# A change to a kernel

A Trainium2 kernel in raw Bass. Each change is traced through the code before it is run; then its result is given, and at the end why.

## The inputs

From the reference program:

~~~python
D_MODEL = 1024
BATCH = 1
SEQ = 256
DEPTH = 2
N_EVEN = (DEPTH + 1) // 2
N_ODD = DEPTH // 2
MEM_LEN = 256
NORM_EPS = 1e-6
MLA_HEADS = 8
MLA_NOPE = 64
MLA_ROPE = 32
MLA_QK = MLA_NOPE + MLA_ROPE
MLA_V = 64
MLA_Q_RANK = 384
MLA_KV_RANK = 256
ROPE_BASE = 10000.0
Q_BLOCK = 128
RW_HEADS = 8
RW_HEAD = 64
RW_DIM = RW_HEADS * RW_HEAD
RW_DECAY_LORA = 64
RW_AAA_LORA = 64
RW_GATE_LORA = 128
RW_LN_EPS = 64e-5
MLA_IN = MLA_Q_RANK + MLA_KV_RANK + MLA_ROPE
RW_IN = 3 * RW_DIM + RW_DECAY_LORA + RW_AAA_LORA + RW_GATE_LORA
EVEN_IN = MLA_IN + RW_IN
EVEN_MIX = MLA_HEADS * MLA_V + RW_DIM
SSM_INNER = 2 * D_MODEL
SSM_HEAD = 64
SSM_HEADS = SSM_INNER // SSM_HEAD
SSM_GROUPS = 4
SSM_STATE = 128
SSM_CONV = 4
SSM_CHUNK = 256
SSM_CONV_DIM = SSM_INNER + 2 * SSM_GROUPS * SSM_STATE
ODD_IN = SSM_INNER + SSM_CONV_DIM + SSM_HEADS
X_HEADS = 4
X_HEAD = 128
X_DIM = X_HEADS * X_HEAD
FFN_HIDDEN = -((-8 * D_MODEL) // (3 * 256)) * 256
EPS = 1e-6
CONV_WIDTH = 4
LRU_BLOCKS = 8
def setup_inputs(seed=0):
    out = dict(first_inputs(seed))
    for name, value in second_inputs(seed + 1).items():
        if name != "x":
            out[name + "_2"] = value
    return out
def setup_inputs(seed=0):
    import zlib
    import numpy as np
    out = dict(_drawn_inputs(seed))
    spreads = {}
    factors = {'mla_q_norm': 3.19,
     'mla_q_hnorm': 3.383,
     'mla_k_hnorm': 4.449,
     'xa_norm_x': 3.919,
     'xa_norm_mem': 2.769,
     'xa_q_hnorm': 3.499,
     'xa_k_hnorm': 3.944,
     'ln_mix_2': 2.69,
     'ln_ffn_2': 2.677,
     'e_lru_b_a_2': 8.0,
     'e_lru_b_i_2': 4.09,
     'e_q_norm_2': 8.0,
     'e_k_norm_2': 8.0,
     'e_sinks_2': 24.368,
     'o_out_norm_2': 21.594}
    for name, (base, spread) in spreads.items():
        noise = np.random.default_rng([zlib.crc32(name.encode()), seed]).standard_normal(out[name].shape)
        drawn = base * np.exp(spread * noise) if base else spread * noise
        out[name] = jnp.asarray(drawn.astype(out[name].dtype))
    for name, factor in factors.items():
        out[name] = (out[name] * factor).astype(out[name].dtype)
    return out
~~~

## The kernel

This version passes the check below. Parts that the changes do not touch are left out, as marked.

~~~python
from contextlib import ExitStack
import numpy as np
import concourse.bass as bass
from concourse import mybir
F32 = mybir.dt.float32
F32R = mybir.dt.float32r
I32 = mybir.dt.int32
U32 = mybir.dt.uint32
ALU = mybir.AluOpType
ACT = mybir.ActivationFunctionType
AX = mybir.AxisListType.X
P = 128
T = 256
TT = T // P
D = 1024
KD = D // P
EPS = 1e-6
NEG = -1e30
LEVELS = [2, 4, 8, 16, 32, 64]
BANKS = 8
BANK = 512
SLOTS = 4
SLOT = 4096
# ... lines 24 to 28 left out
def shape_constants():
# ... lines 30 to 33 left out
    parts = {}
# ... lines 35 to 56 left out
    at, where = 0, {}
# ... lines 58 to 69 left out
ROW_PARAMS = [
# ... lines 71 to 75 left out
    at, where = 0, {}
    for name, layer, n in table:
# ... lines 78 to 83 left out
def laid_out_params(inputs):
    cols = [np.asarray(inputs[name][layer]).reshape(-1, P).T for name, layer, _ in COLUMN_PARAMS]
    cols.append(np.asarray(inputs["o_router_2"][0]).reshape(KD, P, 8).transpose(1, 0, 2).reshape(P, KD * 8))
    rows = [np.asarray(inputs[name][layer]).reshape(1, -1) for name, layer, _ in ROW_PARAMS]
# ... lines 88 to 90 left out
        self.new_semaphore, self.engine, self.sem, self.count = new_semaphore, engine, None, 0
    def enter(self, stage):
        self.sem, self.count = self.new_semaphore(f"{stage}_{self.engine}_done"), 0
    def tick(self):
        self.count += 1
        return self.sem, 1
    def at(self):
        return self.sem, self.count
class Bank:
    def __init__(self, ap):
        self.ap, self.free = ap, None
class Slot:
    def __init__(self, ap, low, sem):
        self.ap, self.low, self.sem, self.loads, self.free, self.lent = ap, low, sem, 0, None, False
def build(nc, a, out, stages=None):
    with ExitStack() as ctx:
        def new_semaphore(name):
# ... lines 108 to 113 left out
        xT_sb = sb("xT", KD * T)
        memT_sb = sb("memT", KD * T)
        ring_base = nc.sbuf_base
        ring = sb("ring", SLOTS * SLOT)
        ring_low = nc.alloc_sbuf_tensor_at("ring_low", [P, SLOTS * SLOT], F32R, offset=ring_base)
        SMALL = -(-(COLUMNS + ROWS + TT) // 8) * 8
        small = sb("small_tensors", SMALL)
        params_landed = new_semaphore("params_landed"), 3 * 16
        def column_param(name, layer=0):
            at, n = COLUMN_AT[name, layer]
            return small[:, at:at + n]
        def row_param(name, layer=0):
            at, n = ROW_AT[name, layer]
# ... lines 127 to 130 left out
        psum = ctx.enter_context(nc.psum_tensor("banks", [P, BANKS * BANK], F32))
        h = h_sb[:].rearrange("p (t d) -> p t d", t=TT)
        xT = xT_sb[:].rearrange("p (k t) -> p k t", t=T)
# ... lines 134 to 141 left out
        memT = memT_sb[:].rearrange("p (k t) -> p k t", t=T)
# ... lines 143 to 145 left out
        ident = const("ident")
        banks = [Bank(psum[:, b * BANK:(b + 1) * BANK]) for b in range(BANKS)]
        turn = [0]
        def take_bank():
            turn[0] += 1
            return banks[(turn[0] - 1) % BANKS]
        part_turn = {}
        def take_bank_of(n, first):
            part_turn[first] = part_turn.get(first, -1) + 1
# ... lines 155 to 160 stand in the diff
            top[0] += cols
            assert top[0] <= ARENA, top[0]
            return ap if dt == F32 else ap.bitcast(dt)
        def split_room(name, cols):
# ... lines 165 to 167 left out
            assert top[0] <= ARENA, top[0]
# ... lines 169 to 174 left out
        def room3(n, m):
            return room(n * m).rearrange("p (n m) -> p n m", m=m)
        V, S, M, G = (Lane(new_semaphore, n) for n in ("vector", "scalar", "tensor", "gpsimd"))
        block = ctx.enter_context(nc.Block())
        waited = {}
        def unseen(eng, *marks):
            for m in marks:
                if isinstance(m, list):
                    yield from unseen(eng, *m)
                elif m is not None and m[1] > waited.get((eng.engine, m[0].name), 0):
# ... lines 185 to 191 left out
            def _(dve):
                for due in unseen(dve, before):
                    dve.wait_ge(*due)
            @block.scalar
            def _(act):
                for due in unseen(act, before):
                    act.wait_ge(*due)
            @block.tensor
            def _(pe):
                for due in unseen(pe, before):
                    pe.wait_ge(*due)
            @block.gpsimd
            def _(pool):
                for due in unseen(pool, before):
                    pool.wait_ge(*due)
            top[0] = keep
        class Params:
            def __init__(self, stage, by_sync=False):
                self.sem, self.loads, self.by_sync = new_semaphore(f"{stage}_params_landed"), 0, by_sync
            def load(self, dst, src):
                self.loads += 1
                if self.by_sync:
                    @block.sync
                    def _(sp):
                        sp.dma_start(dst, src, allow_slow_non_contiguous=True).then_inc(self.sem, 16)
                    return dst
                @block.gpsimd
                def _(pool):
                    pool.dma_start(dst, src, allow_slow_non_contiguous=True).then_inc(self.sem, 16)
                return dst
            def rows(self, src, n):
# ... lines 223 to 225 left out
        def take_slot():
# ... lines 227 to 230 left out
        def load_weights(src, shape3):
            slot = take_slot()
# ... lines 233 to 236 left out
            def _(sp):
                for due in unseen(sp, slot.free):
                    sp.wait_ge(*due)
                sp.dma_start(view, src.rearrange("(k p) n -> p k n", p=shape3[0])).then_inc(slot.sem, 16)
            slot.loads += 1
            return slot, view, low, (slot.sem, 16 * slot.loads)
        def transpose_tiles(src, n_k, ready, dst, gain=None, gain_ready=None):
            marks = []
            for k0 in range(0, n_k, 2):
# ... lines 246 to 256 left out
                turned = M.at()
                if gain is None:
                    @block.scalar
                    def _(act):
                        act.wait_ge(*turned)
                        act.copy(dst[:, k0:k0 + len(ks), :],
                                 bank.ap[:, 0:len(ks) * T].rearrange("p (k t) -> p k t", t=T)).then_inc(*S.tick())
                    bank.free = S.at()
                else:
                    @block.vector
                    def _(dve):
                        for due in unseen(dve, gain_ready):
                            dve.wait_ge(*due)
                        dve.wait_ge(*turned)
# ... lines 271 to 275 left out
        def transpose_split(src, n_k, ready, high, low, gain, gain_ready):
            for k0 in range(0, n_k, 2):
# ... lines 278 to 288 left out
                turned = M.at()
                part = lambda k: bank.ap[:, (k - k0) * T:(k - k0 + 1) * T]
                @block.scalar
                def _(act):
                    for due in unseen(act, gain_ready):
                        act.wait_ge(*due)
                    act.wait_ge(*turned)
# ... lines 296 to 317 left out
            def _(pool):
                for due in unseen(pool, ready):
                    pool.wait_ge(*due)
                pool.tensor_tensor(x, x, const("minus_half")[:, 0:n], ALU.pow).then_inc(*G.tick())
            return G.at()
        def row_rstd(src, n, ready, eps=EPS):
# ... lines 324 to 335 left out
            def _(dve):
                dve.wait_ge(*summed)
                dve.tensor_scalar(rstd, rstd, 1.0 / n, eps, ALU.mult, ALU.add).then_inc(*V.tick())
            return rstd, reciprocal_root(rstd, TT, V.at())
        def norm_rows(src, n, ready, eps=EPS):
            rstd, have = row_rstd(src, n, ready, eps)
            scaled = room3(TT, n)
# ... lines 343 to 349 left out
        def norm_turned(src, n, ready, dst, gain, gain_ready):
            scaled, have = norm_rows(src, n, ready)
# ... lines 352 to 354 left out
        def project(lhs, n_k, w, n_cols, ready, take, first_col=0, rows=P, loaded=None):
            chunk = 512 if n_k <= 8 else 256
            for c0 in range(0, n_cols, chunk):
                n = min(chunk, n_cols - c0)
                if loaded is None:
                    slot, view, _, landed = load_weights(w[:, first_col + c0:first_col + c0 + n], (rows, n_k, n))
                else:
                    slot, view, _, landed = loaded
# ... lines 363 to 376 left out
        def split_piece(view, low_view, shape, landed, after=None):
# ... lines 378 to 382 left out
            def _(act):
                for due in unseen(act, landed, piece_free[at], after):
                    act.wait_ge(*due)
                act.copy(high, view).then_inc(*S.tick())
# ... lines 387 to 390 left out
                    def _(dve):
                        dve.wait_ge(*rounded)
                        dve.tensor_tensor(low_view, view, high.bitcast(F32), ALU.subtract).then_inc(*V.tick())
                    return V.at()
                @block.gpsimd
                def _(pool):
                    pool.wait_ge(*rounded)
                    pool.tensor_tensor(low_view, view, high.bitcast(F32), ALU.subtract).then_inc(*G.tick())
# ... lines 399 to 405 left out
        def project_parts(lhs, n_k, w, n_cols, ready, take, first_col=0, after=None, during={}):
            rows = P
# ... lines 408 to 414 left out
            def split_one(i):
                c0, n, k0, k1 = pieces[i]
# ... lines 417 to 422 left out
            for i, (c0, n, k0, k1) in enumerate(pieces):
# ... lines 424 to 426 left out
                slot, _, low, _ = slot_of_chunk[c0]
# ... lines 428 to 444 left out
        def project_few(w, first_col, n, ready, dst):
            slot, view, low, landed = load_weights(w[:, first_col:first_col + n], (P, KD, n))
# ... lines 447 to 460 left out
            def _(act):
                act.wait_ge(*have)
                act.copy(turned_sb[0:n, :], bank.ap[0:n, 0:T]).then_inc(*S.tick())
# ... lines 464 to 475 left out
            def _(dve):
                dve.wait_ge(*have)
                dve.tensor_copy(dst, bank2.ap[:, 0:TT * n].rearrange("p (t n) -> p t n", t=TT)).then_inc(*V.tick())
# ... lines 479 to 481 left out
        def copy_out(dst):
            def take(ps, mark, t, c0, n):
# ... lines 484 to 486 left out
                    def _(act):
                        act.wait_ge(*mark)
                        act.copy(dst[:, t, c0:c0 + n], ps).then_inc(*S.tick())
                    return S.at()
                @block.vector
                def _(dve):
                    dve.wait_ge(*mark)
                    dve.tensor_copy(dst[:, t, c0:c0 + n], ps).then_inc(*V.tick())
# ... lines 495 to 498 left out
            def _(dve):
                dve.wait_ge(*mark)
                dve.tensor_tensor(h[:, t, c0:c0 + n], h[:, t, c0:c0 + n], ps, ALU.add).then_inc(*V.tick())
            return V.at()
        def both():
            return [V.at(), S.at()]
# ... lines 505 to 516 left out
        def head_norm(x, n_heads, width, ready, gain, scratch):
# ... lines 518 to 540 left out
        def attention(q, k, v, heads, d, dv, scale, y, ready, mask=None, causal=False, sink=None):
# ... lines 542 to 545 left out
            def turn_qk(i):
# ... lines 547 to 557 left out
                turned = M.at()
                @block.scalar
                def _(act):
                    for due in unseen(act, turned, qk_used.get(i - 2)):
                        act.wait_ge(*due)
                    act.copy(qk[0:d, :], bank.ap[0:d, :]).then_inc(*S.tick())
                bank.free = S.at()
                copied[i] = S.at()
            def scores(i):
# ... lines 567 to 580 left out
                def _(dve):
# ... lines 582 to 586 left out
                    else:
                        dve.tensor_scalar(b["s"], bank.ap, scale, None, ALU.mult).then_inc(*V.tick())
# ... lines 589 to 607 left out
            def turn_weights(i):
# ... lines 609 to 629 left out
                turned = M.at()
                p_used[i] = M.at()
                @block.scalar
                def _(act):
                    for due in unseen(act, turned, pt_used.get(i - 2)):
                        act.wait_ge(*due)
                    act.copy(b["pt"], bank.ap).then_inc(*S.tick())
# ... lines 637 to 668 left out
        def invert(groups):
            r4 = lambda ap: ap.rearrange("p (g n) -> p g n", g=4)
            wide = lambda ap: ap.unsqueeze(1).to_broadcast([P, 4, P])
            for g in groups:
                @block.vector
                def _(dve):
# ... lines 675 to 679 left out
                    dve.tensor_tensor(r4(g["X"]), r4(g["X"]), wide(ident), ALU.add).then_inc(*V.tick())
                    dve.tensor_tensor(r4(g["XT"]), r4(g["XT"]), wide(ident), ALU.add).then_inc(*V.tick())
                g["N"].free = V.at()
                g["have"] = V.at()
            for n, s in enumerate(LEVELS):
                for g in groups:
# ... lines 686 to 702 left out
                    @block.scalar
                    def _(act):
                        for due in unseen(act, g.get("y_used")):
                            act.wait_ge(*due)
# ... lines 707 to 720 stand in the diff
                                pe.matmul(bz.ap[:, c], g["XT"][:, c], g["Y"][:, c], start=True, stop=True)
                            last = pe.matmul(bzt.ap[:, c], g["Y"][:, c], g["XT"][:, c], start=True, stop=True)
                        last.then_inc(*M.tick())
                    have = M.at()
                    g["y_used"] = M.at()
                    @block.vector
                    def _(dve):
                        dve.wait_ge(*have)
                        if not final:
                            dve.tensor_tensor(g["X"], g["X"], bz.ap, ALU.add).then_inc(*V.tick())
                        dve.tensor_tensor(g["XT"], g["XT"], bzt.ap, ALU.add).then_inc(*V.tick())
                    if not final:
                        bz.free = V.at()
                    bzt.free = V.at()
                    g["have"] = V.at()
        def mla_and_rwkv():
            QR, KVR, RO, NO, HD = 384, 256, 32, 64, 96
            H = 8
            RW = 512
            MI = QR + KVR + RO
            IN = MI + 3 * RW + 256
            g_in, g_q, g_kv = (column_param(n) for n in ("ev_norm", "mla_q_norm", "mla_kv_norm"))
# ... lines 743 to 745 left out
            proj = room3(TT, IN)
            y = room3(TT, D)
            keep = top[0]
            normed = norm_turned(h, D, None, x_parts, g_in, params_landed)
            project_parts(x_parts, KD, a["ev_w_in"][0], IN, normed, copy_out(proj))
            have = both()
            uq = load_weights(a["mla_w_uq"][0], (P, 3, H * HD))
            ukv = load_weights(a["mla_w_ukv"][0], (P, 2, H * 128))
            @block.vector
            def _(dve):
                dve.wait_ge(rest_sem, 16)
            @block.scalar
            def _(act):
                act.wait_ge(rest_sem, 16)
            @block.tensor
            def _(pe):
                pe.wait_ge(rest_sem, 16)
            @block.gpsimd
# ... lines 764 to 770 stand in the diff
            q = room3(TT, H * HD)
            kv = room3(TT, H * 128)
            k = room3(TT, H * HD)
            ang = room3(TT, 16)
# ... lines 775 to 778 left out
            def _(dve):
                dve.wait_ge(*params_landed)
# ... lines 781 to 805 left out
            def _(act):
                act.wait_ge(*reduced)
                for x in tables:
                    act.activation(x, x, ACT.Sin).then_inc(*S.tick())
# ... lines 810 to 827 stand in the diff
            @block.gpsimd
            def _(pool):
                for due in unseen(pool, kv_have):
                    pool.wait_ge(*due)
                for t in range(TT):
                    pool.tensor_copy(kh[t][:, :, 0:NO], kvh[t][:, :, 0:NO]).then_inc(*G.tick())
                    pool.tensor_copy(kh[t][:, :, NO:HD], proj[:, t, QR + KVR:MI].unsqueeze(1).to_broadcast([P, H, RO])
                                     ).then_inc(*G.tick())
            k_have = G.at()
            done_k = head_norm(flat(k), TT * H, HD, k_have, gh_k, scratch)
# ... lines 838 to 844 left out
            attention(lambda t, i: qh[t][:, i, :], lambda t, i: kh[t][:, i, :], lambda t, i: kvh[t][:, i, NO:128],
                      H, HD, 64, HD ** -0.5, lambda i: y[:, :, i * 64:(i + 1) * 64], rotated,
                      mask=const("causal"), causal=True)
            rwkv(proj[:, :, MI:IN], y[:, :, RW:2 * RW], keep, loaded)
# ... lines 849 to 864 stand in the diff
            names = ("rw_w0", "rw_a0", "rw_k_k", "rw_k_a", "rw_ln_g", "rw_ln_b")
# ... lines 866 to 874 stand in the diff
            shift_sem = new_semaphore("rwkv_shift_landed")
            EVEN = 113
            @block.vector
            def _(dve):
                for due in unseen(dve, slot.free):
                    dve.wait_ge(*due)
                dve.memset(prev[0:1, 0, :], 0.0).then_inc(*V.tick())
            zeroed = V.at()
            @block.sync
            def _(sp):
                for due in unseen(sp, have, slot.free):
                    sp.wait_ge(*due)
                sp.dma_start(prev[1:EVEN, :, :], p[0:EVEN - 1, :, :]).then_inc(shift_sem, 16)
# ... lines 888 to 894 stand in the diff
                        dve.wait_ge(*due)
                    dve.wait_ge(*par.landed())
                    dve.wait_ge(*zeroed)
                    dve.tensor_tensor(prev, prev, p, ALU.subtract).then_inc(*V.tick())
                    dve.wait_ge(*V.at())
# ... lines 900 to 907 stand in the diff
            enter("rwkv", keep)
            par, rows, r_k, w2a2, g2, dead_rows = loaded
            shifted = None
            decay, lr, gate, kk = (room3(TT, RW) for _ in range(4))
            base = top[0]
            r, k, v = (p[:, :, i * RW:(i + 1) * RW] for i in range(3))
            lora = p[:, :, 3 * RW:]
            @block.scalar
            def _(act):
                for due in unseen(act, shifted):
# ... lines 918 to 923 left out
            for j, w in enumerate(widths):
                bank = take_bank()
                @block.tensor
                def _(pe):
# ... lines 928 to 930 left out
                    for t in range(TT):
                        last = pe.transpose(bank.ap[0:w, t * P:(t + 1) * P], lora[:, t, j * 64:j * 64 + w], ident)
                    last.then_inc(*M.tick())
                turned = M.at()
                @block.vector
                def _(dve):
                    for due in unseen(dve, shifted):
                        dve.wait_ge(*due)
                    dve.wait_ge(*turned)
                    dve.tensor_copy(lT[0:w, j, :], bank.ap[0:w, 0:T]).then_inc(*V.tick())
                bank.free = V.at()
            turned = V.at()
            for j, (w, dst, bias) in enumerate(((64, decay, rows["rw_w0"]), (64, lr, rows["rw_a0"]), (128, gate, None))):
                wt = w2a2[j] if j < 2 else g2
                for t in range(TT):
                    bank = take_bank()
                    @block.tensor
                    def _(pe):
                        for due in unseen(pe, bank.free):
                            pe.wait_ge(*due)
                        pe.wait_ge(*turned)
                        pe.wait_ge(*par.landed())
# ... lines 953 to 964 left out
            def _(act):
                act.wait_ge(*have)
                act.activation(decay, decay, ACT.Sigmoid).then_inc(*S.tick())
                act.activation(lr, lr, ACT.Sigmoid).then_inc(*S.tick())
            sig = S.at()
            scratch = room3(TT, RW)
# ... lines 971 to 974 left out
            def _(dve):
                dve.wait_ge(*sig)
                dve.tensor_scalar(decay, decay, -float(np.exp(-0.5)), None, ALU.mult).then_inc(*V.tick())
                dve.tensor_tensor(kk, k, both_tiles(rows["rw_k_k"]), ALU.mult).then_inc(*V.tick())
                dve.wait_ge(*V.at())
                dve.tensor_tensor(scratch, kk, kk, ALU.mult).then_inc(*V.tick())
                dve.wait_ge(*V.at())
                dve.tensor_reduce(norm, by_head(scratch), AX, ALU.add).then_inc(*V.tick())
                dve.wait_ge(*V.at())
                dve.tensor_scalar(norm, norm, 1e-24, None, ALU.max).then_inc(*V.tick())
                dve.tensor_scalar(scratch, lr, 1.0, None, ALU.subtract).then_inc(*V.tick())
                dve.wait_ge(*V.at())
                dve.tensor_tensor(scratch, scratch, both_tiles(rows["rw_k_a"]), ALU.mult).then_inc(*V.tick())
                dve.wait_ge(*V.at())
                dve.scalar_tensor_tensor(out=k, in0=scratch, scalar=1.0, in1=k, op0=ALU.add, op1=ALU.mult).then_inc(*V.tick())
# ... lines 990 to 992 left out
            def _(dve):
                dve.wait_ge(*root)
                dve.tensor_tensor(by_head(kk), by_head(kk), norm.unsqueeze(2).to_broadcast([P, TT * H, N]),
                                  ALU.mult).then_inc(*V.tick())
            have_kk = V.at()
            up, down = room3(TT, RW), room3(TT, RW)
            for t in range(TT):
                bank = take_bank()
                @block.tensor
                def _(pe):
                    for due in unseen(pe, bank.free, log_decay):
                        pe.wait_ge(*due)
                    pe.matmul(bank.ap, const("upto_mid"), decay[:, t, :], start=True, stop=True).then_inc(*M.tick())
                have = M.at()
                @block.scalar
                def _(act):
                    act.wait_ge(*have)
                    act.activation(up[:, t, :], bank.ap, ACT.Exp).then_inc(*S.tick())
                    act.activation(down[:, t, :], bank.ap, ACT.Exp, scale=-1.0).then_inc(*S.tick())
                @block.vector
                def _(dve):
# ... lines 1014 to 1016 left out
                    dve.tensor_tensor(scratch[:, t, :], bank.ap, decay[:, t, :], ALU.subtract).then_inc(*V.tick())
# ... lines 1018 to 1020 left out
            def _(act):
                act.wait_ge(*excl)
                act.activation(scratch, scratch, ACT.Exp).then_inc(*S.tick())
# ... lines 1024 to 1037 left out
            def _(act):
                act.wait_ge(*have)
                act.activation(carry[0:N, :], bank.ap[0:N, 0:H], ACT.Exp).then_inc(*S.tick())
# ... lines 1041 to 1062 left out
            scaled = V.at()
# ... lines 1064 to 1073 left out
            scaled = V.at()
# ... lines 1075 to 1082 left out
            for t in range(TT):
                groups = []
                for g in range(2):
# ... lines 1086 to 1089 left out
                    for j, i in enumerate(heads):
# ... lines 1091 to 1099 left out
                        turned = M.at()
# ... lines 1101 to 1155 left out
                    def _(act):
                        act.wait_ge(*have)
                        act.copy(w["rhs"], bank.ap[:, 0:256]).then_inc(*S.tick())
# ... lines 1159 to 1172 left out
                    def _(act):
                        act.wait_ge(*have)
                        act.copy(w["sa"], bank.ap[:, 0:256]).then_inc(*S.tick())
# ... lines 1176 to 1200 left out
                    def _(act):
                        act.wait_ge(*have)
                        act.copy(y[:, t, hv], bank.ap[:, 0:256]).then_inc(*S.tick())
# ... lines 1204 to 1256 left out
        def project_turned(w, first_col, n_tiles, ready, take):
            behind = []
            for c0 in range(0, n_tiles, 4):
                slot, view, _, landed = load_weights(w[:, first_col + c0 * P:first_col + (c0 + 4) * P], (P, KD, 4 * P))
# ... lines 1261 to 1278 left out
        def project_turned_parts(w, first_col, n_tiles, ready, take):
            behind, split, parts_ready, loaded = [], {}, {}, {}
            def split_one(i):
                c0, j = i // 4 * 4, i % 4
# ... lines 1283 to 1289 left out
            for i in range(n_tiles):
                run_ahead(i, n_tiles, split_one, split, parts_ready)
                slot, _, low, _ = loaded[i // 4 * 4]
# ... lines 1293 to 1311 left out
        def conv_project(w, first_col, n_tiles, taps, bias, params_ready, ready, func, finish, turned_by=project_turned):
# ... lines 1313 to 1315 left out
            def take(i, ps, mark):
# ... lines 1317 to 1357 left out
            def _(act):
                act.wait_ge(*have)
                act.activation(e, e, ACT.Exp, scale=-1.0).then_inc(*S.tick())
            have = S.at()
            @block.vector
            def _(dve):
                dve.wait_ge(*have)
                dve.tensor_scalar(w, e, 1.0, None, ALU.add).then_inc(*V.tick())
            have = V.at()
            @block.scalar
            def _(act):
                act.wait_ge(*have)
                act.activation(lw, w, ACT.Ln).then_inc(*S.tick())
# ... lines 1371 to 1388 left out
        def mamba():
# ... lines 1390 to 1397 left out
            normed = norm_turned(h, D, None, x_parts, g_in, params_landed)
# ... lines 1399 to 1405 left out
            def finish(i, squash, done, free, keep_mark):
# ... lines 1407 to 1411 left out
                def turn():
# ... lines 1413 to 1420 left out
                    turned = M.at()
                    @block.scalar
                    def _(act):
                        act.wait_ge(*turned)
                        act.copy(x[:, :, i * P:(i + 1) * P], bank.ap[:, 0:T].rearrange("p (t n) -> p t n", t=TT)).then_inc(*S.tick())
# ... lines 1426 to 1437 left out
                def _(dve):
                    for due in unseen(dve, dt_have):
                        dve.wait_ge(*due)
                    dve.tensor_tensor(dt, dt, wide(dtb), ALU.add).then_inc(*V.tick())
                @block.scalar
                def _(act):
                    act.activation(alog, alog, ACT.Exp).then_inc(*S.tick())
# ... lines 1445 to 1471 left out
            scaled = G.at()
# ... lines 1473 to 1481 left out
            def _(act):
                for due in unseen(act, z_have):
                    act.wait_ge(*due)
                act.activation(z, z, ACT.Silu).then_inc(*S.tick())
# ... lines 1486 to 1497 left out
                def _(act):
                    act.wait_ge(*have)
                    act.copy(cb[g], bank.ap[:, 0:384]).then_inc(*S.tick())
# ... lines 1501 to 1531 left out
                def _(act):
                    act.wait_ge(*have)
                    act.activation(seg[b], seg[b], ACT.Exp).then_inc(*S.tick())
# ... lines 1535 to 1592 left out
            def _(dve):
                dve.wait_ge(*summed)
                dve.tensor_scalar(r, r, 1.0 / 512, EPS, ALU.mult, ALU.add).then_inc(*V.tick())
            root = reciprocal_root(r, TT * GR, V.at())
            @block.vector
            def _(dve):
                dve.wait_ge(*root)
                dve.tensor_tensor(y8, y8, r.unsqueeze(2).to_broadcast([P, TT * GR, 512]), ALU.mult).then_inc(*V.tick())
            have = V.at()
            yT = [in_three(nc.alloc_sbuf_tensor_at(f"mamba_y_{part}", [P, 16 * T], F32R, offset=arena_base + 4 * at))
                  for part, at in (("high", x_at), ("low", xdt_at))]
            turned = transpose_split(y, 16, have, *yT, g_out, None)
            project_parts(yT, 16, a["od_w_out"][0], D, turned, add_to_h, after=have)
        def cumulate(x, n, ready):
# ... lines 1607 to 1618 left out
            def _(dve):
                dve.wait_ge(*have)
                dve.tensor_copy(cum, bank.ap[:, 0:2 * n].rearrange("p (t n) -> p t n", t=TT)).then_inc(*V.tick())
# ... lines 1622 to 1625 left out
            def _(pe):
# ... lines 1627 to 1629 left out
                for t in range(TT):
                    last = pe.transpose(bank.ap[0:n, t * P:(t + 1) * P], cum[:, t, :], ident)
                last.then_inc(*M.tick())
            have = M.at()
            @block.vector
            def _(dve):
                dve.wait_ge(*have)
                dve.tensor_copy(cumT[0:n, :], bank.ap[0:n, 0:T]).then_inc(*V.tick())
            bank.free = V.at()
# ... lines 1639 to 1686 stand in the diff
            sg = [room(T) for _ in range(4)]
            hid = [room(T) for _ in range(4)]
            hh, hl = ([split_room(f"{stage}_hidden{j}_{part}", T) for j in range(4)] for part in ("high", "low"))
            xh, xl = (split_room(f"{stage}_x_{part}", KD * T).rearrange("p (k t) -> p k t", t=T)
                      for part in ("high", "low"))
            scaled, scaled_ready = norm_rows(h, D, None)
            normed = transpose_split(scaled, KD, scaled_ready, xh, xl, g, params_landed)
# ... lines 1694 to 1697 left out
            up_done, silu_done, product_done, hh_done, hl_done, down_done = (
                new_semaphore(f"{stage}_{n}_done") for n in ("up", "silu", "product", "hidden_high", "hidden_low", "down"))
            up_high, up_low, down_high, down_low = (
                new_semaphore(f"{stage}_{n}_done") for n in ("up_high", "up_low", "down_high", "down_low"))
# ... lines 1702 to 1704 left out
            wg, wu, wd = ([cut(u, *part) for u in units] for part in ((0, 2048, 256), (2048, 4096, 256), (4096, 6144, D)))
            gate_w, up_w, down_w = ([(cut(high[b], *part), cut(low[b], *part)) for b in range(2)]
                                    for part in ((0, 2048, 256), (2048, 4096, 256), (4096, 6144, D)))
            up_banks, acc = banks[0:4], banks[4:8]
            ring_before = [s.free for s in slots]
            banks_before = [b.free for b in banks]
            def run(body, eng):
                assert steps % 4 == 2
# ... lines 1713 to 1717 left out
            def _(sp):
                for due in unseen(sp, ring_before):
                    sp.wait_ge(*due)
                def up_columns(i, b):
                    c = i * (4 * P) + b * (2 * P)
                    if not (isinstance(i, int) and i == 0):
                        sp.wait_ge(up_done, i * 4 + (2 * b - 2))
                    sp.dma_start(wg[b], src("gate", c).rearrange("(k p) n -> p k n", p=P)).then_inc(up_landed[b], 16)
                    sp.dma_start(wu[b], src("up", c).rearrange("(k p) n -> p k n", p=P)).then_inc(up_landed[b], 16)
                def body(i, first, count):
                    for b in range(count // 2):
# ... lines 1729 to 1731 left out
                        if not first:
                            sp.wait_ge(down_done, i * 4 + (2 * b - 2))
                        sp.dma_start(wd[b], src("down", c).rearrange("(k p) n -> p k n", p=P)).then_inc(down_landed[b], 16)
# ... lines 1735 to 1737 left out
            def _(pe):
                for due in unseen(pe, normed, banks_before):
                    pe.wait_ge(*due)
                def up(i, first, j):
# ... lines 1742 to 1744 left out
                    ps = up_banks[j].ap
# ... lines 1746 to 1754 left out
                def down(i, j, start=False, stop=False):
# ... lines 1756 to 1759 left out
                    for t in range(TT):
                        for n in range(2):
                            rows, cols = slice(t * P, (t + 1) * P), slice(n * 512, (n + 1) * 512)
# ... lines 1763 to 1776 left out
            def _(act):
                def up_parts(i, b):
# ... lines 1779 to 1781 left out
                    for n in range(2):
                        c = slice(n * 2048, (n + 1) * 2048)
                        act.copy(high[b][:, c], units[b][:, c]).then_inc(up_high, 1)
                def body(i, first, count):
                    if first:
                        up_parts(0, 0)
                    for j in range(count):
# ... lines 1789 to 1796 left out
                        act.copy(hh[j], hid[j]).then_inc(hh_done, 1)
                        if j % 2 == 1:
                            act.wait_ge(down_landed[b], i * 16 + 16)
                            act.copy(high[b][:, 4096:6144], units[b][:, 4096:6144]).then_inc(down_high, 1)
# ... lines 1801 to 1838 left out
        def experts_by_tile():
# ... lines 1840 to 1854 left out
            rows = room3(TT, D)
# ... lines 1856 to 1858 left out
            def _(dve):
                dve.wait_ge(*have)
                for t in range(TT):
                    dve.tensor_scalar(rows[:, t, :], h[:, t, :], rstd[:, t:t + 1], None, ALU.mult).then_inc(*V.tick())
            normed = transpose_tiles(rows, KD, V.at(), xT, g_col, params_landed)
            @block.vector
            def _(dve):
                dve.wait_ge(*normed)
                dve.wait_ge(*par_row.landed())
                dve.tensor_tensor(rows, rows, g_row.unsqueeze(1).to_broadcast([P, TT, D]), ALU.mult).then_inc(*V.tick())
# ... lines 1869 to 1898 left out
            def _(act):
                act.wait_ge(*have)
                act.activation(w2, w2, ACT.Exp).then_inc(*S.tick())
# ... lines 1902 to 2004 left out
            SLOTS_HERE = 7
# ... lines 2006 to 2010 left out
            landed = [new_semaphore(f"moe_raw{s}_landed") for s in range(SLOTS_HERE)]
# ... lines 2012 to 2023 left out
            def _(sp):
                for due in unseen(sp, ring_before, before_moe):
                    sp.wait_ge(*due)
                def body(i, first):
                    e = sp.value_load(expert_row[0:1, bass.ds(i, 1)], min_val=0, max_val=E - 1)
                    for u in range(HALVES):
                        p, c = pieces[u // 2]
                        part, s = u % 2, u % SLOTS_HERE
# ... lines 2032 to 2046 left out
            def _(pe):
# ... lines 2048 to 2054 left out
                def combine_products(i):
                    pe.wait_ge(sems["y_done"], i + 1)
                    for n in range(4):
                        t, half = n // 2, n % 2
# ... lines 2059 to 2216 left out
        def lru_and_window():
# ... lines 2218 to 2222 left out
            gq, gk, sinks = (row_param(n) for n in ("e_q_norm_2", "e_k_norm_2", "e_sinks_2"))
# ... lines 2224 to 2226 left out
            def _(dve):
                dve.memset(blocks_a, 0.0).then_inc(*V.tick())
                dve.memset(blocks_i, 0.0).then_inc(*V.tick())
            zeroed = V.at()
            @block.gpsimd
            def _(pool):
                pool.wait_ge(*zeroed)
# ... lines 2234 to 2240 left out
            def _(dve):
                dve.wait_ge(*params_landed)
                dve.tensor_scalar(lam, lam, -1.0, None, ALU.mult).then_inc(*V.tick())
# ... lines 2244 to 2253 left out
            HK = H + KVH
# ... lines 2255 to 2269 left out
                def _(act):
                    act.wait_ge(*mark)
                    act.activation(gate[:, i, :], ps, ACT.Gelu_apprx_tanh).then_inc(*S.tick())
# ... lines 2273 to 2324 left out
            def _(act):
                act.wait_ge(*have)
                act.activation(root, root, ACT.Sqrt).then_inc(*S.tick())
# ... lines 2328 to 2345 left out
        def deltanet():
            H, N, W = 8, 128, 1024
# ... lines 2348 to 2372 left out
                    def _(act):
                        act.wait_ge(*turned)
                        act.copy(qkv[:, :, i * P:(i + 1) * P], bank.ap[:, 0:T].rearrange("p (t n) -> p t n", t=TT)).then_inc(*S.tick())
# ... lines 2376 to 2388 left out
                def _(dve):
                    for due in unseen(dve, small_have):
                        dve.wait_ge(*due)
                    dve.tensor_tensor(ld, gab[:, :, W:W + H], wide(dtb), ALU.add).then_inc(*V.tick())
# ... lines 2393 to 2411 left out
                def _(act):
                    act.wait_ge(*mark)
                    act.activation(gab[:, t, c0:c0 + n], ps, ACT.Silu).then_inc(*S.tick())
# ... lines 2415 to 2458 left out
            def _(act):
                act.wait_ge(*have)
                act.activation(grow, cum, ACT.Exp).then_inc(*S.tick())
                act.activation(to_end, to_end, ACT.Exp).then_inc(*S.tick())
# ... lines 2463 to 2476 left out
            def _(dve):
                dve.wait_ge(*have)
                dve.tensor_copy(cumT[0:H, :], bank.ap[0:H, 0:T]).then_inc(*V.tick())
                dve.tensor_copy(betaT[0:H, :], bank.ap[0:H, T:2 * T]).then_inc(*V.tick())
# ... lines 2481 to 2528 left out
                    def _(act):
                        act.wait_ge(*have)
                        act.activation(w["DT"], w["DT"], ACT.Exp).then_inc(*S.tick())
# ... lines 2532 to 2670 left out
            def _(dve):
                for due in unseen(dve, V.at(), gate_have):
                    dve.wait_ge(*due)
                dve.tensor_tensor(y, y, gab[:, :, 0:W], ALU.mult).then_inc(*V.tick())
# ... lines 2675 to 2682 left out
        def _(sp):
            sp.dma_start(h, a["x"][0].rearrange("(t p) d -> p t d", p=P)).then_inc(x_sem, 16)
            sp.dma_start(consts[:, CONSTANTS.shape[1] - 16:], a["constants"][:, CONSTANTS.shape[1] - 16:]).then_inc(const_sem, 16)
            sp.dma_start(consts[:, 0:FIRST], a["constants"][:, 0:FIRST]).then_inc(const_sem, 16)
# ... lines 2687 to 2695 left out
        def _(dve):
            dve.wait_ge(const_sem, 32)
            dve.wait_ge(x_sem, 16)
        @block.scalar
        def _(act):
            act.wait_ge(x_sem, 16)
        @block.tensor
        def _(pe):
            pe.wait_ge(const_sem, 32)
        @block.gpsimd
        def _(pool):
            pool.wait_ge(const_sem, 32)
# ... lines 2708 to 2735 left out
        last = [lane.at() for lane in (V, S, M, G) if lane.count]
# ... lines 2737 to 2747 left out
    columns, rows = laid_out_params(inputs)
# ... lines 2749 to 2758 left out
~~~

## The check

Each version is built for the chip and then run in the instruction-level simulator with its race detector on. The run must end, and the outputs must be finite and agree with the reference within bounds. A version can fail by a data race, a semaphore race, a deadlock, NaN or inf, wrong values, a read of memory that it has not written, or a refusal by the build. The simulator fills memory that was never written with NaN and refuses most reads of bytes that still belong to an earlier tile.

## Change 1, to the kernel above

~~~diff
--- before.py
+++ after.py
@@ -155,6 +155,8 @@
             return banks[first + part_turn[first] % n]
         slots = [Slot(ring[:, s * SLOT:(s + 1) * SLOT], ring_low[:, s * SLOT:(s + 1) * SLOT], new_semaphore(f"ring{s}_landed")) for s in range(SLOTS)]
         slot_turn = [0]
+        memory_slot = slots[SLOTS - 1]
+        memory_kv = memory_slot.ap.rearrange("p (l t n) -> p l t n", l=2, t=TT)
         top = [0]
         def room(cols, dt=F32):
             ap = arena[:, top[0]:top[0] + cols]
@@ -707,14 +709,14 @@
                         act.wait_ge(*have)
                         act.copy(g["Y"], bank.ap).then_inc(*S.tick())
                     bank.free = S.at()
-                    have = S.at()
+                    g["y_have"] = S.at()
+                final = n == len(LEVELS) - 1
+                for g in groups:
                     bz, bzt = take_bank(), take_bank()
-                    final = n == len(LEVELS) - 1
                     @block.tensor
                     def _(pe):
-                        for due in unseen(pe, bz.free, bzt.free):
+                        for due in unseen(pe, bz.free, bzt.free, g["y_have"]):
                             pe.wait_ge(*due)
-                        pe.wait_ge(*have)
                         for j in range(4):
                             c = slice(j * P, (j + 1) * P)
                             if not final:
@@ -764,7 +766,7 @@
             def _(pool):
                 pool.wait_ge(rest_sem, 16)
             top[0] = 14200
-            memory_once()
+            mem_ready = memory_once()
             top[0] = keep
             cqT = room(3 * T).rearrange("p (k t) -> p k t", t=T)
             ckvT = room(2 * T).rearrange("p (k t) -> p k t", t=T)
@@ -810,18 +812,24 @@
             rope_ready = S.at()
             before_norms = top[0]
             write_shift = rwkv_shift(proj[:, :, MI:IN], have)
-            loaded, mu, mu_slot = rwkv_load(have)
+            loaded, mu = rwkv_load(have, uq[0])
             top[0] = before_norms
-            n1 = norm_turned(proj[:, :, 0:QR], QR, have, cqT, g_q, params_landed)
-            write_shift(loaded[0], mu, mu_slot)
+            s1, s1_ready = norm_rows(proj[:, :, 0:QR], QR, have)
+            s2, s2_ready = norm_rows(proj[:, :, QR:QR + KVR], KVR, have)
+            n1 = transpose_tiles(s1, 3, s1_ready, cqT, g_q, params_landed)
+            n2 = transpose_tiles(s2, 2, s2_ready, ckvT, g_kv, params_landed)
+            shifted = write_shift(loaded[0], mu)
             project(cqT, 3, a["mla_w_uq"][0], H * HD, n1, copy_out(q), loaded=uq)
             q_have = both()
+            uq[0].free = [uq[0].free, shifted]
             scratch = room(TT * H * HD).rearrange("p (n m) -> p n m", m=HD)
             flat = lambda x: x.rearrange("p t (h n) -> p (t h) n", n=HD)
-            n2 = norm_turned(proj[:, :, QR:QR + KVR], KVR, have, ckvT, g_kv, params_landed)
             done_q = head_norm(flat(q), TT * H, HD, q_have, gh_q, scratch)
             project(ckvT, 2, a["mla_w_ukv"][0], H * 128, n2, copy_out(kv), loaded=ukv)
             kv_have = both()
+            for layer in range(2):
+                for half in range(2):
+                    memory_product(layer, half, mem_ready[layer], shifted)
             kvh = [kv[:, t, :].rearrange("p (h n) -> p h n", h=H) for t in range(TT)]
             qh = [q[:, t, :].rearrange("p (h n) -> p h n", h=H) for t in range(TT)]
             kh = [k[:, t, :].rearrange("p (h n) -> p h n", h=H) for t in range(TT)]
@@ -849,16 +857,14 @@
             y_have = both()
             turned = transpose_split(y, KD, y_have, *x_parts, None, None)
             project_parts(x_parts, KD, a["ev_w_out"][0], D, turned, add_to_h, after=y_have)
-        def rwkv_load(have):
+        def rwkv_load(have, shared):
             RW = 512
             par = Params("rwkv", by_sync=True)
-            slot = take_slot()
-            slot.lent = True
             @block.sync
             def _(sp):
-                for due in unseen(sp, have, slot.free):
+                for due in unseen(sp, have):
                     sp.wait_ge(*due)
-            mu = par.load(slot.ap[:, 0:3 * RW + 256], a["rw_mu"][0].partition_broadcast(P))
+            mu = par.load(shared.ap[:, SLOT - 3 * RW - 256:SLOT], a["rw_mu"][0].partition_broadcast(P))
             top[0] = ARENA - 3 * RW - 7 * RW
             w2a2 = [par.load(room(RW)[0:64, :], a[n][0]) for n in ("rw_w2", "rw_a2")]
             g2 = par.load(room(RW), a["rw_g2"][0])
@@ -866,9 +872,10 @@
             dead_rows = arena[:, top[0]:top[0] + 4 * RW]
             rows = {n: par.rows(a[n][0], RW) for n in names}
             r_k = par.rows(a["rw_r_k"][0].rearrange("h n -> (h n)"), RW)
-            return (par, rows, r_k, w2a2, g2, dead_rows), mu, slot
+            return (par, rows, r_k, w2a2, g2, dead_rows), mu
         def rwkv_shift(p, have):
             slot = take_slot()
+            assert slot is memory_slot
             slot.lent = True
             wide = p.shape[2]
             prev = slot.ap[:, 0:TT * wide].rearrange("p (t n) -> p t n", t=TT)
@@ -888,7 +895,7 @@
                 for t in range(TT):
                     sp.dma_start(prev[EVEN:P, t, :], p[EVEN - 1:P - 1, t, :]).then_inc(shift_sem, 16)
                 sp.dma_start(prev[0:1, 1, :], p[P - 1:P, 0, :]).then_inc(shift_sem, 16)
-            def write(par, mu, mu_slot):
+            def write(par, mu):
                 @block.vector
                 def _(dve):
                     for due in unseen(dve, (shift_sem, 64)):
@@ -900,8 +907,7 @@
                     dve.tensor_tensor(prev, prev, mu.unsqueeze(1).to_broadcast([P, TT, wide]), ALU.mult).then_inc(*V.tick())
                     dve.wait_ge(*V.at())
                     dve.tensor_tensor(p, p, prev, ALU.add).then_inc(*V.tick())
-                slot.free = mu_slot.free = V.at()
-                slot.lent = mu_slot.lent = False
+                return V.at()
             return write
         def rwkv(p, y, keep, loaded):
             RW, H, N = 512, 8, 64
@@ -1639,48 +1645,80 @@
             return {"ap": cumT, "ready": V.at()}, {"ap": cum, "ready": copied}
         def cross(layer):
             H, N = 4, 128
-            g_x, g_m = column_param("xa_norm_x", layer), column_param("xa_norm_mem", layer)
+            g_x = column_param("xa_norm_x", layer)
             gq, gk = row_param("xa_q_hnorm", layer), row_param("xa_k_hnorm", layer)
             enter(f"cross{layer}")
             q = room3(TT, H * N)
-            kv = room3(TT, 2 * H * N)
+            kv = memory_kv[:, layer]
             y = room3(TT, H * N)
             yT = room(4 * T).rearrange("p (k t) -> p k t", t=T)
-            mT = room(KD * T).rearrange("p (k t) -> p k t", t=T)
-            @block.vector
-            def _(dve):
-                dve.wait_ge(*params_landed)
-                for k in range(KD):
-                    dve.tensor_scalar(mT[:, k, :], memT[:, k, :], g_m[:, k:k + 1], None, ALU.mult).then_inc(*V.tick())
-            m_have = V.at()
-            scaled, scaled_ready = norm_rows(h, D, None)
-            project(mT, KD, a["xa_wkv"][layer], 2 * H * N, m_have, copy_out(kv))
-            kv_have = both()
-            normed = transpose_tiles(scaled, KD, scaled_ready, xT, g_x, params_landed)
-            project(xT, KD, a["xa_wq"][layer], H * N, normed, copy_out(q))
-            q_have = both()
+            normed = norm_turned(h, D, None, xT, g_x, params_landed)
             scratch = room(TT * H * N).rearrange("p (n m) -> p n m", m=N)
             parts = {}
             for t in range(TT):
                 kt = kv[:, t, 0:H * N].rearrange("p (h n) -> p h n", n=N)
-                parts[t] = head_norm(kt, H, N, [kv_have, V.at()], gk, scratch[:, 0:H, :])
+                parts[t] = head_norm(kt, H, N, [V.at()], gk, scratch[:, 0:H, :])
+            project(xT, KD, a["xa_wq"][layer], H * N, normed, copy_out(q))
+            q_have = both()
             q_done = head_norm(q.rearrange("p t (h n) -> p (t h) n", n=N), TT * H, N, [q_have, V.at()], gq, scratch)
             have = attention(lambda t, i: q[:, t, i * N:(i + 1) * N], lambda t, i: kv[:, t, i * N:(i + 1) * N],
                              lambda t, i: kv[:, t, (H + i) * N:(H + i + 1) * N], H, N, N, N ** -0.5,
                              lambda i: y[:, :, i * N:(i + 1) * N], [q_done, parts[1]])
             turned = transpose_tiles(y, 4, have, yT)
+            if layer == 1:
+                memory_slot.free, memory_slot.lent = [M.at(), V.at()], False
             project(yT, 4, a["xa_wo"][layer], D, turned, add_to_h)
         def memory_once():
             mem = room3(TT, D)
             par = Params("mem")
             par.load(mem, a["mem"][0].rearrange("(t p) d -> p t d", p=P))
             rstd, have = row_rstd(mem, D, par.landed())
+            gains = [column_param("xa_norm_mem", layer) for layer in range(2)]
             @block.vector
             def _(dve):
                 dve.wait_ge(*have)
                 for t in range(TT):
                     dve.tensor_scalar(mem[:, t, :], mem[:, t, :], rstd[:, t:t + 1], None, ALU.mult).then_inc(*V.tick())
-            return transpose_tiles(mem, KD, V.at(), memT)
+            scaled = V.at()
+            for k0 in range(0, KD, 2):
+                bank = take_bank()
+                @block.tensor
+                def _(pe):
+                    for due in unseen(pe, bank.free, scaled):
+                        pe.wait_ge(*due)
+                    for k in (k0, k0 + 1):
+                        for t in range(TT):
+                            at = (k - k0) * T + t * P
+                            last = pe.transpose(bank.ap[:, at:at + P], mem[:, t, k * P:(k + 1) * P], ident)
+                    last.then_inc(*M.tick())
+                turned = M.at()
+                part = lambda k: bank.ap[:, (k - k0) * T:(k - k0 + 1) * T]
+                @block.scalar
+                def _(act):
+                    for due in unseen(act, params_landed):
+                        act.wait_ge(*due)
+                    act.wait_ge(*turned)
+                    for k in (k0, k0 + 1):
+                        act.activation(xT[:, k, :], part(k), ACT.Identity, scale=gains[0][:, k:k + 1]).then_inc(*S.tick())
+                @block.vector
+                def _(dve):
+                    for due in unseen(dve, params_landed):
+                        dve.wait_ge(*due)
+                    dve.wait_ge(*turned)
+                    for k in (k0, k0 + 1):
+                        dve.tensor_scalar(memT[:, k, :], part(k), gains[1][:, k:k + 1], None, ALU.mult).then_inc(*V.tick())
+                bank.free = [V.at(), S.at()]
+            return S.at(), V.at()
+        def memory_product(layer, half, ready, after):
+            def take(ps, mark, t, c0, n):
+                @block.scalar
+                def _(act):
+                    for due in unseen(act, mark, after):
+                        act.wait_ge(*due)
+                    act.copy(memory_kv[:, layer, t, half * 512:(half + 1) * 512], ps).then_inc(*S.tick())
+                return S.at()
+            project((xT, memT)[layer], KD, a["xa_wkv"][layer], 512, ready, take, first_col=half * 512)
+            return S.at()
         def swiglu(stage, gain, src, n_pairs):
             g = column_param(*gain)
             enter(stage)
~~~

### Trace

1. The hunks in order.
 - Allocation: `memory_slot = slots[3]`, and `memory_kv` views its 4096 columns as 2 layers x 2 tiles x 1024.
 - `invert`: one loop over groups becomes two, with the wait mark kept in `g["y_have"]`.
 - `mla_and_rwkv`: keeps the marks from `memory_once`. It hoists the kv low-rank norm, keeps the mark that the shift now returns, and adds four `memory_product` calls.
 - `rwkv_load`: `mu` moves into the tail of the uq slot.
 - `rwkv_shift`: asserts that it got `memory_slot`, and no longer returns that slot.
 - `cross`: reads k/v from `memory_kv`, drops its own memory projection, and frees the slot at layer 1.
 - `memory_once`: writes two gained copies, `xT` (ACT, layer 0) and `memT` (DVE, layer 1).
 - `memory_product`: projects one 512-column half into `memory_kv`.

2. Does `assert slot is memory_slot` hold? IN = 672 + 1536 + 256 = 2464. A chunk of 512 columns at 8 k-tiles fills a 4096-column slot, so `ev_w_in` would take five slots: 0, 1, 2, 3, 0. Then uq gets 1, ukv gets 2 and the shift gets 3. The chunking lines of `project_parts` and the body of `take_slot` are left out. On this count the assert holds.

3. Does `mu` collide with uq's weights? uq is 3 x 768 = 2304 columns. `mu` starts at `SLOT - 3 * RW - 256` = 4096 - 1792 = 2304 and ends at 4096, so the two abut without overlap. The removed block waited for the free mark of its own slot. Slot 1's earlier users were already waited for on the same SP stream by uq's own `for due in unseen(sp, slot.free)`. `mu` is read after `dve.wait_ge(*par.landed())`, and its load is counted in that `Params`.

4. Can slot 1 be refilled while DVE still reads `mu`? After uq's product, `uq[0].free = [uq[0].free, shifted]` adds the mark of the final shift add. `unseen` recurses into lists. No printed load lies between the uq product and that assignment, so the next fill waits for both marks.

5. `memory_product` by hand. With slot 3 lent, the loads go to slots 0, 1, 2, 0 if lent slots are skipped. Each is 8 x 512 = 4096 columns.
 - First trip: slot 0 waits for its last projection chunk.
 - Second: slot 1 waits for uq and `shifted`.
 - Third: slot 2 waits for the ukv product.
 - Fourth: slot 0 waits for the first memory product.
 None of these marks needs a later SP instruction. The shift and parameter DMAs were issued on SP earlier, so no cycle forms.

6. What about overwriting `prev` in slot 3? `prev` spans 2 x 1792 = 3584 columns of the slot, and DVE's last read of it is `dve.tensor_tensor(p, p, prev, ALU.add)`. The ACT copy waits for `unseen(act, mark, after)` with `after = shifted`, which is the mark ticked by that add. The four destinations, two layers by two halves over both tiles, cover all 4096 columns before any read.

7. Inputs of those products: layer 0 reads `xT`, ready on `S.at()`, and layer 1 reads `memT`, ready on `V.at()`. Both marks are taken after the last k-pair. Might `xT` still be in use when ACT writes it? ACT first waits for `turned`. Should `xT` alias the split input, the earlier PE products precede those transposes, and the Trainium skill's TensorE page says MATMULs start and complete in program order. `cqT` and `ckvT` are separate rooms, and `cross` rewrites `xT` only after its `enter`.

8. The bank in `memory_once`: ACT reads `part(k)` with `ACT.Identity` and DVE reads the same `part(k)`. Both wait only for `turned`, so nothing orders the two reads. Is that a fault? No data changes between them, and `bank.free = [V.at(), S.at()]` stops PE from overwriting before both finish. The Trainium skill's PSUM page does say that a ScalarE read and a VectorE read of one bank and quadrant at once raise a collision on the chip. Whether the simulator's detector counts two reads is not settled by the printed lines. The passing rwkv loop also sends one bank to two ACT `Exp` reads and a DVE subtract, but the DVE's waits there are left out. This stays open as the chief risk. The operands are legal: one PSUM input each, and a [P, 1] scale from SBUF.

9. `invert`, first level with two groups: each group takes a Y bank, copies it out on ACT and sets `bank.free` in the same trip. The second loop then takes pairs. The number of takes per level is unchanged. PE waits for bz, bzt and `g["y_have"]`, which replaces the old `have`. A middle level: Y is rewritten only after `y_used`, the mark of the second products. X and XT are updated after those products' mark. Last level: `final` is set before its only printed uses, and bz is untouched, as before. No stale mark appears.

10. The two low-rank norms: s1 has 768 columns and s2 has 512, both allocated before `scratch`, so these rooms and `scratch` total the same as before in a different order. `write_shift` alters `p` from column MI = 672 on, while s2 reads columns 384 to 640. DVE's wait for the shift DMA precedes the uq copies, and those DMAs depend only on `have` and `zeroed`.

11. `cross` no longer waits for `kv_have`. Who orders ACT's writes of `memory_kv` before `head_norm`? `enter` makes each compute engine wait for `before`. The lines forming `before` are left out, though the rwkv stage already sets `shifted = None` after its own `enter`, relying on the same barrier. The removed DVE wait on `params_landed` is still carried by the gain transpose inside `norm_turned`. The shared `scratch` is serialised by `[V.at()]` for each tile and `[q_have, V.at()]` for q.

12. Does slot 3 survive to layer 1? Ordinary loads should skip it while it is lent. `swiglu` addresses the ring directly, with two units of 6144 columns, 12288 in all, exactly slots 0 to 2 if packed from the start. The lines placing the units are left out, as is the stage order. At layer 1, `[M.at(), V.at()]` is taken after attention, so the last PE reads and the in-place norm precede any refill.

13. Weighing: slot arithmetic, marks and values all close on printed lines or on consistent counts. The riskiest new access is the paired ACT and DVE read of one PSUM bank in `memory_once`. It is two reads of unchanged data, and `bank.free = [V.at(), S.at()]` guards the next PE write. Behind it come the unseen unit placement in `swiglu` and the slot rotation. The forecast is a pass, with a bank conflict as the likeliest alternative.

Verdict before the run: it passes the check (chance of passing: 69 in 100).

### Result

The version failed with a data race.

~~~text
PsumBankConflict: PSUM bank conflict (core 0): Activation READ(banks) and the earlier DVE READ(banks) both use PSUM bank 6, partitions 0-31, and nothing orders them: the earlier instruction is DVE instruction #31 and engine Activation is only synchronized with DVE instructions through #29.
Prior Instruction I-755 : DVE TensorScalarPtr out=[dt.float32@memT_set+256:[[2048, 128], [1, 256]]] in=[dt.float32@banks_set+3328:[[4096, 128], [1, 256]], dt.float32@small_tensors_set+190:[[1512, 128], [1, 1]]] op0=AluOpType.mult reverse0=False op1=AluOpType.bypass reverse1=False apply_transpose=False is_tensor_scalar_addr=False is_scalar_tensor_tensor=False is_tensor_tensor_scan=False negate_second_output=False  update:S[mix0_vector_done]++1
Current Instruction I-749 : ACT Activation wait:S[mix0_tensor_done]>=25 out=[dt.float32@xT_set:[[2048, 128], [1, 256]]] in=[dt.float32@banks_set+3072:[[4096, 128], [1, 256]], 0, dt.float32@small_tensors_set+21:[[1512, 128], [1, 1]], 0] func=ActivationFunctionType.Identity  update:S[mix0_scalar_done]++1
~~~

## Trying a fix

Step 8 names this fault. In the first pair of `memory_once`, ACT I-749 fills `xT` from bank 6 after `mix0_tensor_done` 25, and DVE I-755 (`memT_set+256`, `banks_set+3328`) reads that bank. DVE needs a wait on ACT's mark; other printed hunks add no such pair.

~~~diff
--- before.py
+++ after.py
@@ -1706,4 +1706,5 @@
                         dve.wait_ge(*due)
                     dve.wait_ge(*turned)
+                    dve.wait_ge(*S.at())
                     for k in (k0, k0 + 1):
                         dve.tensor_scalar(memT[:, k, :], part(k), gains[1][:, k:k + 1], None, ALU.mult).then_inc(*V.tick())
~~~

The ACT block comes first in each trip, so `S.at()` in the DVE block names the second ACT read, and DVE enters the bank only afterwards. ACT waits for nothing that this DVE block supplies, so no cycle forms, and no space or tick count changes. What remains is a later fault that the early stop hid: the lent slot's life through `swiglu`, or the order of `memory_kv` into `cross`. A pass is likely. Chance of passing: 83 in 100.

The patched version passed the check.

The run confirms that ordering DVE's reads after ACT's closes the conflict, and no fault hidden behind it appeared; the patched version was not run on a chip. This cures the fault without undoing any hunk. It gives up the overlap of the two readers on one bank, which was itself the fault. The kept `dve.wait_ge(*turned)` is now implied through ACT. The `swiglu` placement and the other hunks passed together, so none is proven alone.

## Why change 1 failed

The deciding rule is that two engines may not access one PSUM bank and quadrant at the same time, two reads at different columns included; the Trainium skill's PSUM page gives it. Before the change, `transpose_tiles` without a gain had ACT as the one reader of each bank, and `bank.free = S.at()` held back the next PE write.

A chip would be harmed when the reads overlap, which the shared release on `turned` makes likely. The page reports an error status and mostly wrong data for a ScalarE read against a VectorE read.

The trace in hindsight. Step 8 reached the pair and left it open: "Whether the simulator's detector counts two reads is not settled by the printed lines." It had just cited a rule that covers reads against reads. The check's failure list names a data race without saying that a PSUM bank conflict counts as one; the result shows that it does. The step argued from unchanged data, but the rule concerns simultaneous access, not values. `bank.free = [V.at(), S.at()]` guards the next PE write and orders nothing between the two readers.

Step 13 then offered that same line against the risk, though it kept a bank conflict as the likeliest alternative. The printed waits sufficed for a verdict: both blocks hold on `params_landed` and `turned`, and in the failing version the DVE block names no `S` mark and the ACT block no `V` mark.

The counts in steps 2, 3 and 6 hold. Step 10 says that the shift DMAs "depend only on `have` and `zeroed`". Their printed wait is `unseen(sp, have, slot.free)`, and it is DVE that waits for `zeroed`, in `write`. This had no effect on the result.

To carry over. When a change lets a second engine read or write a PSUM bank and quadrant that another engine uses, look for a wait that orders the two accesses: a shared wait on the producer, a combined free mark or disjoint columns do not order them.
